# A change to a kernel

A Trainium2 kernel in raw Bass. Each change is traced through the code before it is run; then its result is given, and at the end why.

## The inputs

From the reference program:

~~~python
D_MODEL = 1024
BATCH = 1
SEQ = 1024
DEPTH = 1
DEC_BATCH = 8
DEC_SEQ = 1
PAST_LEN = 512
PAGE_SIZE = 128
D_MIX = D_MODEL
D_GROUP = D_MIX // 4
HEAD_DIM = D_GROUP // 4
H_FOX = D_GROUP // HEAD_DIM
H_NSA = D_GROUP // HEAD_DIM
G_NSA = 2
H_MEM = D_GROUP // HEAD_DIM
D_FOX = H_FOX * HEAD_DIM
D_NSA = H_NSA * HEAD_DIM
D_POOL = D_GROUP
D_MEMX = H_MEM * HEAD_DIM
KV_NSA = G_NSA * HEAD_DIM
POOL_WINDOWS = (2, 4, 8, 16)
N_POOL_GROUPS = len(POOL_WINDOWS)
POOL_GW = D_POOL // N_POOL_GROUPS
POOL_BUF = max(POOL_WINDOWS) - 1
N_MEM = 256
NSA_BLOCK = 64
NSA_TOPN = 16
NSA_WINDOW = 512
NSA_CMP_HID = 256
Q_BLOCK = 128
FGT_BIAS_MEAN = 3.0
RMS_EPS = 1e-6
NEG_INF = -1e30
FORCE_SCORE = 1e4
D_IN = 3 * D_FOX + H_FOX + D_NSA + 6 * KV_NSA + 3 * H_NSA + D_POOL + D_MEMX + D_MIX
kernel_name = "hymba_fox_nsa_pool_decoder_step"
F32 = jnp.float32
_drawn_inputs = setup_inputs
def setup_inputs(seed: int = 0) -> dict:
    key = jax.random.key(seed)
    k = jax.random.split(key, 24)
    n_pages = PAST_LEN // PAGE_SIZE
    n_used = DEC_BATCH * n_pages
    n_phys = n_used + max(1, n_used // 4)
    w_buf = min(NSA_WINDOW, PAST_LEN)
    def nrm(kk, shape, s=1.0):
        return s * jax.random.normal(kk, shape, F32)
    return {
        "x_prompt": nrm(k[0], (BATCH, SEQ, D_MODEL)),
        "x_sample": nrm(k[1], (DEC_BATCH, DEC_SEQ, D_MODEL)),
        "cache_fox_kv": nrm(k[2], (DEPTH, n_phys, PAGE_SIZE, 2, H_FOX, HEAD_DIM)),
        "cache_fox_lf": jax.nn.log_sigmoid(FGT_BIAS_MEAN + nrm(k[3], (DEPTH, n_phys, PAGE_SIZE, H_FOX))),
        "cache_nsa_kv": nrm(k[4], (DEPTH, n_phys, PAGE_SIZE, 4, G_NSA, HEAD_DIM)),
        "state_nsa_win": nrm(k[5], (DEPTH, DEC_BATCH, w_buf, 2, G_NSA, HEAD_DIM)),
        "state_pool": nrm(k[6], (DEPTH, DEC_BATCH, POOL_BUF, D_POOL)),
        "cache_mem_kv": nrm(k[7], (DEPTH, DEC_BATCH, N_MEM, 2, H_MEM, HEAD_DIM)),
        "page_table": jax.random.permutation(k[8], n_phys)[:n_used].reshape(DEC_BATCH, n_pages).astype(jnp.int32),
        "mem_prompt": nrm(k[9], (BATCH, N_MEM, D_MODEL)),
        "norm_g": 1.0 + nrm(k[10], (DEPTH, D_MODEL), 0.05),
        "w_in": nrm(k[11], (DEPTH, D_MODEL, D_IN), D_MODEL ** -0.5),
        "b_fgt": FGT_BIAS_MEAN + nrm(k[12], (DEPTH, H_FOX), 0.5),
        "nsa_pe": nrm(k[13], (DEPTH, 2, NSA_BLOCK, HEAD_DIM), 0.1),
        "nsa_w1": nrm(k[14], (DEPTH, 2, NSA_BLOCK * HEAD_DIM, NSA_CMP_HID), (NSA_BLOCK * HEAD_DIM) ** -0.5),
        "nsa_w2": nrm(k[15], (DEPTH, 2, NSA_CMP_HID, HEAD_DIM), (NSA_CMP_HID / 2.0) ** -0.5),
        "pool_w": nrm(k[16], (DEPTH, N_POOL_GROUPS, POOL_GW, POOL_GW), POOL_GW ** -0.5),
        "pool_scale": 1.0 + nrm(k[17], (DEPTH, D_POOL), 0.1),
        "w_mem_kv": nrm(k[18], (DEPTH, D_MODEL, 2 * D_MEMX), D_MODEL ** -0.5),
        "w_out": nrm(k[19], (DEPTH, D_MIX, D_MODEL), D_MIX ** -0.5),
        "final_g": 1.0 + nrm(k[20], (D_MODEL,), 0.05),
    }
def setup_inputs(seed=0):
    import zlib
    import numpy as np
    out = dict(_drawn_inputs(seed))
    spreads = {}
    factors = {'cache_fox_lf': 4.847, 'nsa_pe': 4.883}
    for name, (base, spread) in spreads.items():
        noise = np.random.default_rng([zlib.crc32(name.encode()), seed]).standard_normal(out[name].shape)
        drawn = base * np.exp(spread * noise) if base else spread * noise
        out[name] = jnp.asarray(drawn.astype(out[name].dtype))
    for name, factor in factors.items():
        out[name] = (out[name] * factor).astype(out[name].dtype)
    return out
~~~

## The kernel

This version passes the check below. Parts that the changes do not touch are left out, as marked.

~~~python
from contextlib import ExitStack
import concourse.bass as bass
from concourse import mybir
F32 = mybir.dt.float32
F32R = mybir.dt.float32r
BF16 = mybir.dt.bfloat16
I32 = mybir.dt.int32
ALU = mybir.AluOpType
ACT = mybir.ActivationFunctionType
AX = mybir.AxisListType
P = 128
D = 1024
# ... lines 13 to 16 left out
NQ = T // P
H = 4
DH = 64
# ... lines 20 to 53 left out
def attention_units():
    mem = [("mem", j, i2, 0, 4) for i2 in range(NQ // 2) for j in range(2)]
# ... lines 56 to 58 left out
    return mem, fox, sorted(nsa, key=lambda u: -u[4])
MEM_U, FOX_U, NSA_U = attention_units()
UNITS = MEM_U + FOX_U + NSA_U
G0 = [0]
for _u in UNITS:
    G0.append(G0[-1] + 2 * ((_u[4] + 3) // 4))
def groups(u):
    return [(G0[u] + n, e, c) for n, (e, c) in
            enumerate((e, c) for e in range(2) for c in range(0, UNITS[u][4], 4))]
# ... lines 68 to 85 left out
O_AT = {"fox": 0, "mem": 2, "sel": 4, "win": 4, "pool": 6}
CHUNK = [0, 1, 6, 7, 2, 3, 4, 5]
Q_AT = {"mem": 2, "fox": 0, "sel": 0, "win": 0}
K_AT = {"mem": 6, "fox": 4, "sel": 4, "win": 6}
PHASE = [(0, len(MEM_U)), (len(MEM_U), len(MEM_U) + len(FOX_U)), (len(MEM_U) + len(FOX_U), len(UNITS))]
ZK = AT["z", 3]
KEY_SLOT = {(i, c): 2 * i + c for i in range(4) for c in range(2)}
def score_bank(u, e):
    return 2 * e + (u % 2 if UNITS[u][4] <= 4 else 0)
# ... lines 95 to 100 left out
def build(nc, x_p, x_s, c_fox, c_lf, c_nsa, st_win, st_pool, c_mem, ptab, mem_p, norm_g, w_in, b_f, pe_, w1,
# ... lines 102 to 104 left out
    with ExitStack() as ctx:
# ... lines 106 to 120 left out
        PP = sb("PP", [P, 4 * 1024])
        OB = sb("OB", [P, 4096 + NJ * (R_ALL + 1)])
        ident = sb("ident", [P, P])
# ... lines 124 to 163 left out
        def sums_at(u):
            if UNITS[u][0] == "mem":
                return KW[:, u % 2 * 256:(u % 2 + 1) * 256], VW[:, 0:256]
            return XT[:, u % 2 * P:(u % 2 + 1) * P], XT[:, 512:512 + P]
        def turned_p(u, e, b, n):
            c = (0 if UNITS[u][0] == "mem" else 2 * TT) + e * 1024 + b * P
# ... lines 170 to 175 left out
        slope_row = OB[:, 7296:7424]
        FG = OB[:, 7424:7424 + (NQ + 1) * 16].rearrange("p (t c) -> p t c", t=NQ + 1)
        hh = HH[:, 0:KC * TT].rearrange("p (k t) -> p k t", k=KC)
        hl = HL[:, 0:KC * TT].rearrange("p (k t) -> p k t", k=KC)
        woh, wol = hh[:, :, 0:D], hl[:, :, 0:D]
        mth, mtl = hh[:, :, T - NMEM:T], hl[:, :, T - NMEM:T]
        TH = WH[:, :, :, :].rearrange("p s k c -> p (s k c)")
        TL = WL[:, :, :, :].rearrange("p s k c -> p (s k c)")
        nat = NAT[:, :].rearrange("p (t c) -> p t c", t=NQ)
        vw = VW[:, :].rearrange("p (t c) -> p t c", t=NQ)
        kw = KW[:, :].rearrange("p (t c) -> p t c", t=4)
        oT = OB[:, 0:8192].rearrange("p (c t) -> p c t", c=KC)
        FT = OB[:, 4096:4096 + NJ * (R_ALL + 1)].rearrange("p (j r) -> p j r", j=NJ)
        xr = OB[:, 0:4096].rearrange("p (s c) -> p s c", s=4)
        xn = OB[:, 4096:6144].rearrange("p (s c) -> p s c", s=2)
        gbc = OB[:, 6144:7168]
        def pair_slot(q):
            if q < 16:
                where = PP[:, q * 256:(q + 1) * 256]
            elif 20 <= q < 28:
                where = NAT[:, (q - 20) * 512 + 256:(q - 19) * 512]
            else:
                where = VW[:, q % 4 * 256:(q % 4 + 1) * 256]
            return where.rearrange("p (a c) -> p a c", a=2)
        w1s = PP[:, :].rearrange("p (s j e) -> p s j e", s=2, j=8)
        HS = KW[:, 0:2 * R_ALL].rearrange("p (a r) -> p a r", a=2)
        PS = ctx.enter_context(nc.psum_tensor("PS", [P, 8, 512], F32))
        def bk(i):
            return PS[:, i, :]
        def flat(b0, blocks):
            if blocks <= 4:
                return bk(b0)[:, 0:blocks * P]
            return PS[:, b0:b0 + 2, :].rearrange("p a c -> p (a c)")[:, 0:blocks * P]
        G2 = NAT[:, 0:2048].rearrange("p (s c) -> p s c", s=2)
        gf = NAT[:, 2048:3072]
        XN8 = XC[:, 80:88]
        def ft_cols(n):
            return FT[:, :, R_PROMPT:R_ALL].rearrange("p j (g b n) -> p b g n j", g=2, b=NB)[:, n]
        def ft_prompt(par, g):
            return FT[par * DH:(par + 1) * DH, :, g * NCB:(g + 1) * NCB].rearrange("p j n -> p n j")
        def xt_pairs(par, g):
            return XT[g * DH:(g + 1) * DH, 0:T].rearrange("p (n j r) -> p r n j", n=NCB, r=2)[:, par]
        def nat_place(what, j):
            return {"memk": (nat, P * j), "memv": (nat, 256 + P * j), "foxk": (nat, P * j),
                    "foxv": (nat, 256 + P * j), "kc": (nat, 0), "vc": (nat, P), "ks": (nat, 256),
                    "vs": (nat, 384), "kw": (kw, 0), "vw": (vw, 0)}[what]
        def nat_free(eng, m):
# ... lines 223 to 260 left out
        s_pv = sem("s_pv")
        s_rb = sem("s_rb")
        s_rt = sem("s_rt")
# ... lines 264 to 276 left out
        s_pair = [sem(f"s_pair{n}") for n in range(NB)]
# ... lines 278 to 352 left out
        def _(pe):
            mm, tr = nc.tensor.matmul, nc.tensor.transpose
# ... lines 355 to 368 left out
            def item(i):
# ... lines 370 to 378 left out
                for k in range(KC):
                    last = tr(bk(2 * (i % 2) + k // 4)[:, (k % 4) * P:(k % 4) * P + rows],
                              src[:, k * P:(k + 1) * P], ident[0:rows, 0:rows])
                last.then_inc(s_itT, 1)
            def passes(out, lhs, rhs, k):
                mm(out, lhs[0], rhs[0], start=(k == 0), stop=False)
                mm(out, lhs[0], rhs[1], start=False, stop=False)
                return mm(out, lhs[1], rhs[0], start=False, stop=(k == KC - 1))
# ... lines 387 to 416 left out
            def natural(m):
# ... lines 418 to 421 left out
                for side, tiles in enumerate(halves):
                    out = job_a() if side == 0 else job_d()
                    for n, t in enumerate(tiles):
                        if what == "memk":
                            last = tr(out[:, n * P:(n + 1) * P], AUG[:, 6 + TILES[m][1], t * P:(t + 1) * P], ident[:, :])
                        elif what == "foxk":
                            last = tr(out[:, n * P:(n + 1) * P], AUG[:, 4 + TILES[m][1], t * P:(t + 1) * P], ident[:, :])
                        elif what in ("ks", "kw"):
                            slot = {"ks": 4, "kw": 6}[what]
                            for a in range(2):
                                last = tr(out[:, n * P + a * DH:n * P + a * DH + DH],
                                          AUG[0:DH, slot + a, t * P:(t + 1) * P], ident[0:DH, 0:DH])
                        else:
                            last = tr(out[:, n * P:(n + 1) * P], XT[:, t * P:(t + 1) * P], ident[:, :])
                    last.then_inc(s_TA if side == 0 else s_TD, 1)
            def scores(u):
                what, j, i, k0, nk = UNITS[u]
                done = u - 2 if nk <= 4 and u and UNITS[u - 1][4] <= 4 else u - 1
# ... lines 440 to 442 left out
                if what == "mem":
                    for a in range(2):
                        for e in range(2):
                            r = slice(e * DH, (e + 1) * DH)
                            last = mm(bk(score_bank(u, e))[:, a * NMEM:(a + 1) * NMEM],
# ... lines 448 to 455 left out
                for c, n, e in parts:
                    r = slice(e * DH, (e + 1) * DH)
                    mm(bk(score_bank(u, e) + c // 4)[:, 0:n * P], q[r, i * P:(i + 1) * P],
                       k[r, (k0 + c) * P:(k0 + c + n) * P], start=True, stop=False)
                for c, n, e in parts:
# ... lines 461 to 467 left out
                    last = mm(bk(score_bank(u, e) + c // 4)[:, 0:n * P], one, bias, start=False, stop=not inside[c])
                for c, n, e in parts:
                    for b in inside[c]:
                        last = mm(bk(score_bank(u, e) + c // 4)[:, (b - c) * P:(b - c + 1) * P], identb[:, :],
                                  masks[b][:, :], start=False, stop=(b == inside[c][-1]))
                last.then_inc(s_S, 1)
            def turn_p(u):
                pe.wait_ge(s_P, 2 * (u + 1))
                for g, e, c in groups(u):
                    if g >= 3:
                        pe.wait_ge(s_cD if g % 2 else s_cA, even(g - 2) if g % 2 else odd(g - 2))
                    for b in range(c, min(c + 4, UNITS[u][4])):
                        p0 = prob_slot(u) + e * 1024 + b * P
                        last = tr(bk(4 + g % 3)[:, (b - c) * P:(b - c + 1) * P], PP[:, p0:p0 + P], ident[:, :])
                    last.then_inc(s_pT, 1)
            def weigh_v(u):
                what, j, i, k0, nk = UNITS[u]
                pe.wait_ge(s_cD, even(G0[u + 1]))
                pe.wait_ge(s_cA, odd(G0[u + 1]))
                if u:
                    pe.wait_ge(s_on, u)
                wide = 2 if what == "mem" else 1
                for b in range(2 if what == "mem" else nk):
                    for e in range(2):
                        h, t = 2 * j + e, k0 + b
                        v = {"fox": nat[:, t, 256 + h * DH:256 + (h + 1) * DH],
                             "mem": nat[:, t, 256 + h * DH:256 + (h + 1) * DH],
                             "sel": nat[:, t, 384 + j * DH:384 + (j + 1) * DH],
                             "win": vw[:, t, j * DH:(j + 1) * DH]}[what]
                        if what == "mem":
                            p_ = turned_p(u, e, 0, 4).rearrange("p (a t c) -> p t a c", a=2, t=2)[:, b]
                        else:
                            p_ = turned_p(u, e, b, 1)
                        mm(bk(7)[e * DH:(e + 1) * DH, 0:wide * P], v, p_, start=(b == 0),
                           stop=(b == (1 if what == "mem" else nk - 1)))
                pe.wait_ge(s_rb, u + 1)
                for a in range(wide):
                    last = tr(bk(7)[:, (2 + a) * P:(3 + a) * P], sums_at(u)[0][:, a * P:(a + 1) * P], ident[:, :])
                last.then_inc(s_pv, 1)
# ... lines 507 to 518 stand in the diff
            def pair_job(n, kind):
                out = job_a() if n % 2 == 0 else job_d()
                pe.wait_ge(s_pair[n], 128 * (kind + 1))
                for a in range(2):
                    q = 16 * kind + 2 * n + a
                    for g in range(2):
                        last = tr(out[:, (2 * g + a) * P:(2 * g + a + 1) * P],
                                  pair_slot(q)[:, g, :], ident[:, :])
                last.then_inc(s_TA if n % 2 == 0 else s_TD, 1)
                mark["pair", kind, n] = (s_TA, nA[0]) if n % 2 == 0 else (s_TD, nD[0])
            def compress(kind):
                out = job_d()
                tr(out[:, 0:NJ], pes[:, kind, :], ident[64:96, 64:96]).then_inc(s_TD, 1)
                jobs_taken()
                pe.wait_ge(s_fta, kind + 1)
                pe.wait_ge(s_ftd, kind + 1)
                for c in range(4):
                    n = 4 * kind + c
                    pe.wait_ge(s_w1[n % 2], 16 * (n // 2 + 1))
                    for jj in range(8):
                        j = 8 * c + jj
                        for e in range(2):
                            last = mm(bk(e)[:, 0:R_ALL + 1], w1s[:, n % 2, jj, e * P:(e + 1) * P], FT[:, j, :],
                                      start=(j == 0), stop=(j == NJ - 1))
                    last.then_inc(s_w1u, 1)
            def compress_out(kind):
                pe.wait_ge(s_hs, kind + 1)
                if kind == 0:
                    out = job_a()
                    for a in range(2):
                        mm(out[0:DH, 0:R_PROMPT], W2[:, 0, a, :], HS[:, a, 0:R_PROMPT], start=(a == 0), stop=(a == 1))
                    for g in range(2):
                        c0 = R_PROMPT + g * NB * SCB
                        for a in range(2):
                            last = mm(out[g * DH:(g + 1) * DH, 64:64 + NB * SCB], W2[:, 0, a, :],
                                      HS[:, a, c0:c0 + NB * SCB], start=(a == 0), stop=(a == 1))
                    last.then_inc(s_TA, 1)
                else:
                    out = job_d()
                    for h in range(H):
                        g = h // 2
                        for a in range(2):
                            mm(out[32 * h:32 * h + NCB, h * DH:(h + 1) * DH], HS[:, a, g * NCB:(g + 1) * NCB],
                               W2[:, 1, a, :], start=(a == 0), stop=(a == 1))
                    for g in range(2):
                        c0 = R_PROMPT + g * NB * SCB
                        for a in range(2):
                            last = mm(out[0:NB * SCB, 256 + g * DH:256 + (g + 1) * DH], HS[:, a, c0:c0 + NB * SCB],
                                      W2[:, 1, a, :], start=(a == 0), stop=(a == 1))
                    last.then_inc(s_TD, 1)
            def gates():
                taken(6)
                out = job_d()
                for t in range(NQ + 1):
                    rows = NB if t == NQ else P
                    last = tr(out[0:rows, t * 16:(t + 1) * 16], XT[0:16, t * P:t * P + rows], ident[0:16, 0:16])
                last.then_inc(s_TD, 1)
            def forget_t():
                pe.wait_ge(s_lf, 1)
                for half in range(2):
                    out = job_d()
                    for t in range(4):
                        last = tr(out[0:H, t * P:(t + 1) * P], lf[:, 4 * half + t, :], ident[:, :])
                    last.then_inc(s_TD, 1)
            def cmp_scores():
# ... lines 584 to 586 left out
                for i in range(NQ):
                    for j in range(2):
                        for e in range(2):
                            r = slice(e * DH, (e + 1) * DH)
                            last = mm(out[e][:, (2 * i + j) * NCB:(2 * i + j + 1) * NCB],
                                      AUG[r, j, i * P:(i + 1) * P], KCa[r, j, :], start=True, stop=True)
                last.then_inc(s_TD, 1)
            def cmp_turn():
                pe.wait_ge(s_cm, 1)
                for half in range(2):
                    out = job_a() if half == 0 else job_d()
                    for t in range(4 * half, 4 * half + 4):
                        last = tr(out[:, (t % 4) * P:(t % 4 + 1) * P], PP[:, 1024 + t * P:1024 + (t + 1) * P], ident[:, :])
                    last.then_inc(s_TA if half == 0 else s_TD, 1)
            def cmp_out():
                jobs_taken()
                for j in range(2):
                    for half in range(2):
                        out = job_a() if half == 0 else job_d()
                        mm(out, PP[:, 3072 + j * P:3072 + (j + 1) * P], PP[:, 2048 + half * 512:2560 + half * 512],
                           start=True, stop=True).then_inc(s_TA if half == 0 else s_TD, 1)
            def pool_last(j):
                taken(21 + j)
                out = job_d()
                tr(out[0:15, 0:P], PP[:, j * 1056 + T:j * 1056 + T + 15], ident[:, :]).then_inc(s_TD, 1)
            def pool_map(j):
                pe.wait_ge(s_pd, j + 1)
                for half in range(2):
                    out = job_a() if half == 0 else job_d()
                    for a in range(2):
                        r = slice(a * DH, (a + 1) * DH)
                        last = mm(out[r, :], PLW[r, j, :], POOLD[r, j, half * 512:(half + 1) * 512], start=True,
                                  stop=True)
                    last.then_inc(s_TA if half == 0 else s_TD, 1)
            def sample_new():
                for q in range(2):
                    out = job_a() if q == 0 else job_d()
                    for n in range(4):
                        last = tr(out[0:NB, n * P:(n + 1) * P], VS[:, 4 * q + n, :], ident[:, :])
                    last.then_inc(s_TA if q == 0 else s_TD, 1)
                out = job_a()
                for n in range(8):
                    last = tr(out[0:NB, n * DH:(n + 1) * DH], KNs[:, n, :], ident[DH:P, DH:P])
                last.then_inc(s_TA, 1)
            JOBS = [("A", 0, [(pg, 0) for pg in range(4)]), ("D", 0, [(pg, 1) for pg in range(4)]),
                    ("A", 1, [(pg, 0) for pg in range(4)]), ("D", 2, [(pg, 0) for pg in range(4)]),
                    ("A", 3, [(pg, a) for a in range(2) for pg in range(2)])]
            def keys_t(b):
                for jn, (side, br, blocks) in enumerate(JOBS):
# ... lines 636 to 647 left out
                    for n, (pg, a) in enumerate(blocks):
                        last = tr(out[:, n * P:(n + 1) * P], ring[:, br, pg * width + a * P:pg * width + a * P + P],
                                  ident[:, :])
                    last.then_inc(s_TA if side == "A" else s_TD, 1)
            def key_scores(b):
# ... lines 653 to 655 left out
                mm(PS[0:32, 0, :], QZF[:, 0, b, :], KT[0], start=first, stop=False)
                mm(PS[32:64, 0, :], QZN[:, b, :], KT[2], start=first, stop=end)
                mm(PS[64:96, 0, :], QZN[:, b, :], KT[3], start=first, stop=end)
                for a in range(2):
                    mm(PS[96:128, 0, 0:256], QZM[:, a, b, :], KT[4][:, a * 256:(a + 1) * 256],
                       start=(first and a == 0), stop=(end and a == 1))
                last = mm(PS[0:32, 0, :], QZF[:, 1, b, :], KT[1], start=False, stop=end)
                last.then_inc(s_sS, 1)
            def sample_keys():
# ... lines 665 to 677 left out
                for b in range(NB):
                    for a in range(2):
                        mm(PS[0:32, 4, 0:1], QZF[:, a, b, :], KNF[:, a, b:b + 1], start=(b == 0 and a == 0),
                           stop=(b == NB - 1 and a == 1))
                for b in range(NB):
                    mm(PS[32:64, 4, 0:1], QZN[:, b, :], KNS[:, b:b + 1], start=(b == 0), stop=(b == NB - 1))
                for b in range(NB):
                    mm(PS[64:96, 4, 0:1], QZN[:, b, :], KNW[:, b:b + 1], start=(b == 0), stop=(b == NB - 1))
                for b in range(NB):
                    last = mm(PS[0:32, 5, 0:SCB], QZN[:, b, :], KCs[:, b * SCB:(b + 1) * SCB], start=(b == 0),
                              stop=(b == NB - 1))
                last.then_inc(s_sS, 1)
            def sample_values():
# ... lines 691 to 695 left out
                for pg in range(NPG):
                    last = tr(out[:, pg * P:(pg + 1) * P], X[:, pg * P:(pg + 1) * P], ident[:, :])
                last.then_inc(s_TA, 1)
                out = job_d()
                tr(out[0:NB, 0:P], XN8[:, :], ident[:, :])
                tr(out[0:NB * SCB, P:P + 32], XC[0:32, 16:16 + NB * SCB], ident[0:32, 0:32]).then_inc(s_TD, 1)
                pe.wait_ge(s_psd, 1)
                out = job_a()
                for j in range(2):
                    last = tr(out[:, j * NB:(j + 1) * NB], PSUMS[:, j * P:(j + 1) * P], ident[0:NB, 0:NB])
# ... lines 706 to 708 left out
                for j in range(2):
                    for a in range(2):
                        last = mm(out[a * DH:(a + 1) * DH, j * NB:(j + 1) * NB], PLW[a * DH:(a + 1) * DH, j, :],
                                  PLT[a * DH:(a + 1) * DH, j, :], start=True, stop=True)
                last.then_inc(s_TD, 1)
            def values(b):
# ... lines 715 to 719 left out
                for pg in range(NPG):
                    for br, width, npg in ((0, 256, NPG), (1, P, NPG), (2, P, NPG), (3, 256, 2)):
                        if pg == 0:
                            pe.wait_ge(s_kv[br], (64 if br in (0, 1) else 16) * (NB + b + 1))
                        if pg >= npg:
                            continue
                        last = mm(PS[32 * br:32 * br + 32, 6 + p % 2, b % 2 * 256:b % 2 * 256 + width],
                                  PTs[:, pg, 32 * br:32 * br + 32], v_ring[br][:, pg * width:(pg + 1) * width],
                                  start=(pg == 0), stop=(pg == npg - 1))
                        if pg == npg - 1:
                            last.then_inc(s_vr, 1)
            def values_new():
                pe.wait_ge(s_ve, 3)
                mm(PS[0:32, 6, 0:256], PTn[:, 0:32], VNEW[:, 0:256], start=True, stop=True)
                mm(PS[32:64, 6, 0:P], PTn[:, 32:64], VNEW[:, 4 * P:5 * P], start=True, stop=False)
                mm(PS[32:64, 6, 0:P], PTc[:, :], VCs[:, :], start=False, stop=True)
                mm(PS[64:96, 6, 0:P], PTn[:, 64:96], VNEW[:, 5 * P:6 * P], start=True, stop=True).then_inc(s_vn, 1)
            def values_turn():
                pe.wait_ge(s_vt, 1)
                mm(bk(7)[0:DH, 0:96], OACC[:, :], SELM[:, :], start=True, stop=True).then_inc(s_vo, 1)
# ... lines 740 to 763 left out
            for step, n in STEPS:
# ... lines 765 to 780 left out
                elif step == "attend":
# ... lines 782 to 788 left out
                    else:
                        taken(20)
                        pe.wait_ge(s_kb, 1)
                        attend(len(MEM_U) + len(FOX_U), len(UNITS))
# ... lines 793 to 821 left out
        def _(act):
# ... lines 823 to 834 left out
            def copy(out, in_, scale=None):
                if scale is None:
                    return act1(out, in_, ACT.Copy)
                return act1(out, in_, ACT.Copy, scale=scale)
# ... lines 839 to 849 left out
            def hi(i):
# ... lines 851 to 853 left out
                dst = mth[:, :, i * P:(i + 1) * P] if i < 2 else hh[:, :, (i - 2) * P:(i - 2) * P + rows]
                copy(dst, src).then_inc(s_hi, 1)
            def take(m):
# ... lines 857 to 862 left out
                if what == "gate":
                    act.wait_ge(s_TD, mark["natural", 3][1])
                    copy(cut(XT[0:16, :]), PS[0:16, 3 * s:3 * s + 3, 0:CH]).then_inc(s_eva, 1)
                elif what == "z":
                    act1(cut(AUG[:, j, :]), PS[:, 3 * s:3 * s + 3, 0:CH], ACT.Silu).then_inc(s_eva, 1)
                elif what == "memk":
                    copy(AUG[0:DH, 6 + j, 0:NMEM], bk(4 + s)[0:DH, 0:NMEM]).then_inc(s_eva, 1)
                elif what == "memv":
# ... lines 871 to 873 left out
                    copy(XT[0:DH, 0:NMEM], bk(4 + s)[0:DH, 0:NMEM]).then_inc(s_eva, 1)
                elif what in QNI:
                    copy(QNs[:, QNI[what] + 2 * j, :], news, SCALE)
                    copy(cut(AUG[0:DH, 2 + j if what == "memq" else j, :]), src, SCALE).then_inc(s_eva, 1)
                elif what in KNI:
                    slot = {"foxk": 4 + j, "ks": 4, "kw": 6}[what]
                    copy(KNs[:, KNI[what] + 2 * j, :], news)
                    if what != "foxk":
                        copy(cut(AUG[DH:P, slot, :]), src)
                    copy(cut(AUG[0:DH, slot, :]), src).then_inc(s_eva, 1)
                else:
                    copy(VS[0:DH, VSI[what, j], :], news)
                    if what == "pool":
                        copy(cut(PP[0:DH, j * 1056 + 15:j * 1056 + 15 + TT]), src).then_inc(s_eva, 1)
                    else:
                        xt_free(act, m)
                        copy(cut(XT[0:DH, :]), src).then_inc(s_eva, 1)
            def hi_part(t):
                cols = NB if t == NQ else P
                act.wait_ge(s_g, t + 1)
                if t >= 2:
                    act.wait_ge(s_y, t - 1)
                gg = G2[:, t % 2, :].rearrange("p (k c) -> p k c", k=KC)[:, :, 0:cols]
                hv = TH[:, (1 - t % 2) * 1024:(2 - t % 2) * 1024].rearrange("p (k c) -> p k c", k=KC)[:, :, 0:cols]
                copy(hv, gg).then_inc(s_gh, 1)
            def out_hi(j0, j1):
                for j in range(j0, j1):
                    act.wait_ge(s_wo[j % 4], 16 * (j // 4 + 1))
                    copy(woh[:, :, j * P:(j + 1) * P], wo_raw(j)).then_inc(s_woh, 1)
            def take_chunk(m, c):
                if c == 2:
                    act.wait_ge(s_proj, m + 1)
                else:
                    act.wait_ge(s_zp, 2 * (m - ZK) + c + 1)
                act1(AUG[:, TILES[m][1], c * CH:(c + 1) * CH], bk(1 + c)[:, 0:CH],
                     ACT.Silu).then_inc(s_eva if c == 2 else s_zt, 1)
            def natural(m):
                what, j, _ = TILES[m]
                out = job()
                nat_free(act, m)
                n = {"memk": 1, "memv": 1, "kw": 2}.get(what, 4)
# ... lines 915 to 921 stand in the diff
                            if u >= 2:
                                act.wait_ge(s_pT, G0[u - 1])
                            c, nk = prob_slot(u) + e * 1024, UNITS[u][4]
                            if UNITS[u][0] == "mem":
                                for a in range(2):
                                    k = 4 * (u % 4) + 2 * e + a
                                    last = act1(PP[:, c + a * NMEM:c + (a + 1) * NMEM],
                                                bk(score_bank(u, e))[:, a * NMEM:(a + 1) * NMEM], ACT.Exp,
                                                bias=stat[:, k:k + 1], accum_out=stat[:, 16 + k:17 + k])
                            else:
                                k = 4 * (u % 4) + e
                                last = act1(PP[:, c:c + nk * P], flat(score_bank(u, e), nk), ACT.Exp,
                                            bias=stat[:, k:k + 1], accum_out=stat[:, 16 + k:17 + k])
                            last.then_inc(s_P, 1)
                    if u0 <= u - 1 < u1:
                        for g, e, c in groups(u - 1):
                            if g % 2:
                                n = min(4, UNITS[u - 1][4] - c)
                                act.wait_ge(s_pT, g + 1)
# ... lines 941 to 950 stand in the diff
            const(bfb[:, :], b_f.partition_broadcast(P))
            const(pes[:, :, :], pe_[0].rearrange("k (j r) d -> j k (r d)", r=2))
            const(W2[:, :, :, :], w2[0].rearrange("k (a p) d -> p k a d", p=P))
            const(PLW[:, :, :], pool_w[0].rearrange("(j a) c e -> (a c) j e", a=2))
            for a in range(2):
                const(PLS[a * DH:(a + 1) * DH, :, :],
                      pool_s.rearrange("o (j a e) -> o a j e", a=2, e=DH)[:, a].partition_broadcast(DH))
            for step, n in STEPS:
                if step == "item":
                    if n < 9:
                        square(n + 2)
                    hi(n)
                elif step == "project":
                    take(n)
                elif step == "natural":
                    natural(n)
                elif step == "pair" and n % 2 == 0:
                    out = job()
                    if n >= 8:
                        act.wait_ge(s_w1u, 4)
                    done(copy(ft_cols(n % 8), out.rearrange("p (g n j) -> p g n j", g=2, n=8)))
# ... lines 972 to 979 left out
                elif step == "compress":
# ... lines 981 to 983 left out
                    for par in range(2):
                        last = copy(ft_prompt(par, 0), xt_pairs(par, 0))
                    last.then_inc(s_fta, 1)
                    act.wait_ge(s_w1u, 4 * (n + 1))
                    for a in range(2):
                        link(copy(peb[:, a:a + 1], bk(a)[:, R_ALL:R_ALL + 1]))
# ... lines 990 to 992 left out
                elif step == "compressed":
                    if n == 0:
                        out = job()
                        for r in (slice(0, DH), slice(DH, P)):
                            copy(KCa[r, :, :], out[0:DH, 0:R_PROMPT].rearrange("p (g n) -> p g n", g=2))
                        done(copy(KCs[:, :], out[:, 64:64 + NB * SCB]))
# ... lines 999 to 1001 left out
                elif step == "cmp_turn":
                    out = job()
                    done(copy(PP[:, 2048:2560], out))
                elif step == "cmp_out":
                    for j in range(2):
                        out = job()
                        done(copy(oT[:, O_AT["sel"] + j, 0:512], out))
                elif step == "pool_map":
                    out = job()
                    done(copy(oT[:, O_AT["pool"] + n, 0:512], out))
                elif step == "sample_new":
                    out = job()
                    act.wait_ge(s_nst, 80)
                    done(copy(VNEW[:, 0:512], out[0:NB, :]))
                    out = job()
                    done(copy(KNEW, out[0:NB, :]))
                elif step == "sample_keys":
                    act.wait_ge(s_qz, 1)
                    for i in range(4):
                        for c in range(3):
                            take_chunk(ZK + i, c)
                            b = KEY_SLOT.get((i, c))
                            if b is not None:
                                for k in (0, 2, 4):
# ... lines 1026 to 1029 left out
                                    done(copy(KT[k], out))
                elif step == "sample_values":
# ... lines 1032 to 1041 left out
                    done(copy(PTs.rearrange("p g r -> p (g r)"), out))
                    hi_part(0)
                    out = job()
                    done(copy(PLT.rearrange("p j b -> p (j b)"), out[:, 0:2 * NB]))
# ... lines 1046 to 1060 left out
        def _(dve):
# ... lines 1062 to 1132 left out
            def natural(m):
# ... lines 1134 to 1137 left out
                dst, c = nat_place(what, j)
                done(v.tensor_copy(dst[:, n:2 * n, c:c + P], out[:, 0:n * P].rearrange("p (t c) -> p t c", c=P)))
            def negmax(u):
                nk = UNITS[u][4]
                dve.wait_ge(s_S, u + 1)
                for e in range(2):
                    if UNITS[u][0] == "mem":
# ... lines 1145 to 1151 left out
            def spread_sums(u):
                what, j, i, _, _ = UNITS[u]
                n = 4 if what == "mem" else 2
# ... lines 1155 to 1157 left out
                if u >= 2:
                    dve.wait_ge(s_pv, u - 1)
                link(v.reciprocal(r, stat[:, 16 + k:16 + k + n]))
                if what == "mem":
                    v.tensor_copy(sums_at(u)[0].rearrange("p (a e d) -> p e a d", a=2, e=2),
                                  r.rearrange("p (e a) -> p e a", e=2).unsqueeze(3)
                                  .to_broadcast([P, 2, 2, DH])).then_inc(s_rb, 1)
                    return
                if what != "fox":
                    g = H + 6 * j + (1 if what == "sel" else 2)
                    link(v.tensor_tensor(r, r, fga[:, i, g:g + 4:3], ALU.mult))
                v.tensor_copy(sums_at(u)[0].rearrange("p (e d) -> p e d", e=2),
                              r.unsqueeze(2).to_broadcast([P, 2, DH])).then_inc(s_rb, 1)
            def norm(u):
                what, j, i, _, _ = UNITS[u]
                w = 2 * P if what == "mem" else P
                dst = oT[:, O_AT[what] + j, i * w:(i + 1) * w]
                dve.wait_ge(s_rt, u + 1)
                if what in ("mem", "fox"):
                    v.tensor_tensor(dst, bk(7)[:, 0:w], sums_at(u)[1], ALU.mult).then_inc(s_on, 1)
                    return
                part = XT[:, 640 + u % 2 * P:640 + (u % 2 + 1) * P]
                v.tensor_tensor(part, bk(7)[:, 0:P], sums_at(u)[1], ALU.mult).then_inc(s_on, 1)
# ... lines 1181 to 1187 stand in the diff
                        spread_sums(u - 1)
                        for g, e, c in groups(u - 1):
                            if g % 2 == 0:
                                n = min(4, UNITS[u - 1][4] - c)
                                dve.wait_ge(s_pT, g + 1)
# ... lines 1193 to 1200 stand in the diff
                U = PP[:, j * 1056:j * 1056 + 15 + T]
                A, B = NAT[:, 2048:2048 + 15 + T], PP[:, 2112:2112 + 15 + T]
                n = 15 + T
                def add(out, a, lo_, shift, rows=slice(0, P)):
                    link(v.tensor_tensor(out[rows, lo_:n], a[rows, lo_:n], a[rows, lo_ - shift:n - shift], ALU.add))
                add(A, U, 1, 1)
                if j == 0:
                    add(B, A, 3, 2, slice(DH, P))
                    parts = ((0, A, 2), (1, B, 4))
                else:
                    add(B, A, 3, 2)
                    add(A, B, 7, 4)
                    add(B, A, 15, 8, slice(DH, P))
                    parts = ((0, A, 8), (1, B, 16))
                for a, S_, w in parts:
                    r = slice(a * DH, (a + 1) * DH)
                    v.scalar_tensor_tensor(out=POOLD[r, j, 16:T], in0=S_[r, 31:n], scalar=1.0 / w, in1=U[r, 31:n],
                                           op0=ALU.mult, op1=ALU.subtract)
                    link(v.tensor_tensor(POOLD[r, j, 0:16], S_[r, 15:31], rcnt[r, j, :], ALU.mult))
                    last = v.tensor_tensor(POOLD[r, j, 0:16], POOLD[r, j, 0:16], U[r, 15:31], ALU.subtract)
# ... lines 1221 to 1259 left out
            for step, n in STEPS:
# ... lines 1261 to 1277 left out
                elif step == "gates":
                    dve.wait_ge(s_pc, 2)
                    dve.wait_ge(s_cst, 96)
                    link(v.tensor_tensor(slope_row, slope_row, ident[:, :], ALU.mult))
# ... lines 1282 to 1430 left out
                elif step == "sample_values":
                    link(v.tensor_reduce(MH[:, :], ident[:, :].rearrange("p (q h) -> p h q", h=H), AX.X, ALU.add))
# ... lines 1433 to 1439 left out
                    perm = ident[:, :].rearrange("p (r b a o) -> p r o a b", r=4, b=NB, a=2)
# ... lines 1441 to 1529 left out
        def _(pool):
# ... lines 1531 to 1536 left out
            link(g.memset(ident[:, :], 0.0))
            link(g.affine_select(out=ident[:, :], in_=ident[:, :], compare_op=ALU.not_equal, fill=1.0, base=0,
# ... lines 1539 to 1567 left out
            link(g.tensor_copy(identb[:, :], ident[:, :]))
# ... lines 1569 to 1597 left out
            for n, pattern in enumerate(([[8, 128], [0, 8]], [[0, 128], [1, 8]])):
                link(g.iota(KBF[0:64, n, :], pattern=pattern, base=0, channel_multiplier=0,
                            allow_small_or_imprecise_dtypes=True))
                for r in (slice(0, 32), slice(32, 64)):
                    link(g.tensor_scalar(KBF[r, n, :], KBF[r, n, :], ident[r, r.start + n:r.start + n + 1], None, ALU.mult))
# ... lines 1603 to 1611 left out
        def _(sp):
# ... lines 1613 to 1622 left out
            def load_w(m):
                if m >= 2:
                    sp.wait_ge(s_split, m - 1)
                if m == AT["gate", 0]:
                    for dst, c, sem_ in ((slice(0, H), C_F, s_w[m % 2]), (slice(H, 16), C_G, s_wg)):
                        sp.dma_start(WR[:, m % 2, :, dst],
                                     win[:, c:c + dst.stop - dst.start].rearrange("(k p) c -> p k c", p=P)).then_inc(sem_, 16)
                    return
                what, _, c = TILES[m]
                src = (w_mem[0] if what in ("memk", "memv") else win)[:, c:c + P]
                sp.dma_start(WR[:, m % 2, :, :], src.rearrange("(k p) c -> p k c", p=P)).then_inc(s_w[m % 2], 16)
            def page(i):
                return sp.value_load(ptb[0:1, bass.ds(i, 1)], min_val=0, max_val=c_fox.shape[1] - 1)
            def load_pair(q):
                kind, n, half = q // 16, (q % 16) // 2, q % 2
                if q == 0:
                    sp.wait_ge(s_on, PHASE[0][1])
                if q == 20:
                    sp.wait_ge(s_nst, 32)
                if q >= 28:
                    sem_, val = mark["pair", 1, (q - 28) // 2]
                    sp.wait_ge(sem_, val)
                for a in range(2):
                    pg = page(NPG * n + 2 * half + a)
                    for g in range(2):
                        src = c_nsa[0, bass.ds(pg, 1), :, kind, g, :].rearrange("o (j r) d -> (o j) r d", r=2)
                        dst = pair_slot(q)[a * DH:(a + 1) * DH, g, :].rearrange("p (r d) -> p r d", r=2)
                        sp.dma_start(dst, src).then_inc(s_pair[n], 16)
            def load_w1(n):
                kind, c = n // 4, n % 4
                if n >= 2:
                    sp.wait_ge(s_w1u, n - 1)
                src = w1[0, kind, c * 1024:(c + 1) * 1024, :].rearrange("(j p) e -> p j e", p=P)
                sp.dma_start(w1s[:, n % 2, :, :], src).then_inc(s_w1[n % 2], 16)
            def store_nat(dst, what):
                sp.dma_start(dst, what).then_inc(s_nst, 16)
            def jobs_done(step, n):
                a, d = mark[step, n]
                sp.wait_ge(s_fA, a)
                sp.wait_ge(s_fD, d)
            sp.dma_start(ptb[:, :], ptab.rearrange("(o b) n -> o (b n)", o=1)).then_inc(s_pt, 16)
            for i in range(4):
                load_x(i)
            load_w(0)
            load_w(1)
            for i, m in zip(range(4, 11), (2, 3, 4, 5, None, None, None)):
                load_x(i)
                if m is not None and m < 4:
                    load_w(m)
            load_w(4)
            load_w(5)
            load_w(6)
# ... lines 1675 to 1732 left out
            sp.wait_ge(s_on, len(UNITS))
# ... lines 1734 to 1737 left out
            def load_lf(b):
                for pg in range(NPG):
                    pn = page(NPG * b + pg)
                    sp.dma_start(LFP[pg * NB + b:pg * NB + b + 1, :],
                                 c_lf[0, bass.ds(pn, 1)].rearrange("o t h -> o (t h)")).then_inc(s_lfp, 16)
# ... lines 1743 to 1746 left out
            def pages(b):
                return [page(b * NPG + pg) for pg in range(NPG)]
            def load_kv(b, br, kv, pn, slots):
                if br in (0, 1):
                    for pg in range(NPG):
                        if br == 0:
                            dst = slots[0][:, pg * 256:(pg + 1) * 256]
                            src = c_fox[0, bass.ds(pn[pg], 1), :, kv, :, :].rearrange("o t h d -> (o t) (h d)")
                        else:
                            dst = slots[1][:, pg * P:(pg + 1) * P]
                            src = c_nsa[0, bass.ds(pn[pg], 1), :, 2 + kv, :, :].rearrange("o t g d -> (o t) (g d)")
                        sp.dma_start(dst, src).then_inc(s_kv[br], 16)
                elif br == 2:
                    src = st_win[0, bass.ds(b, 1), :, kv, :, :].rearrange("o (t p) g d -> p (o t) (g d)", p=P)
                    sp.dma_start(slots[2][:, 0:512].rearrange("p (t c) -> p t c", t=4), src).then_inc(s_kv[2], 16)
                else:
                    src = c_mem[0, bass.ds(b, 1), :, kv, :, :].rearrange("o (t p) h d -> p (o t) (h d)", p=P)
# ... lines 1764 to 1771 left out
            for pg in range(NPG):
                sp.dma_start(LFT[:, pg * P:(pg + 1) * P],
                             LFR[pg * NB:(pg + 1) * NB, :].rearrange("b (h t) -> b h t", h=H)).then_inc(s_sd, 16)
            sp.dma_start(LFT[:, PAST:PAST + 1], lf[0:NB, NQ, :]).then_inc(s_sd, 16)
            for dst, c in ((GC[32:64, 0:1], 1), (GC[64:96, 0:1], 2), (GC[0:32, 1:2], 0)):
                sp.dma_start(dst, fga[0:NB, NQ, H + c:16:3]).then_inc(s_sd, 16)
# ... lines 1778 to 1864 left out
def kernel(**inputs):
# ... lines 1866 to 1870 left out
    for name in _INS:
        a = np.ascontiguousarray(inputs[name])
        arrays[f"in_{name}"] = a
        args.append(nc.dram_tensor(f"in_{name}", a.shape, mybir.dt.from_np(a.dtype), kind="ExternalInput").ap())
    for i, shape in enumerate(_OUTS):
        args.append(nc.dram_tensor(f"out_{i}", shape, F32, kind="ExternalOutput").ap())
# ... lines 1877 to 1879 left out
~~~

## The check

Each version is built for the chip and then run in the instruction-level simulator with its race detector on. The run must end, and the outputs must be finite and agree with the reference within bounds. A version can fail by a data race, a semaphore race, a deadlock, NaN or inf, wrong values, a read of memory that it has not written, or a refusal by the build. The simulator fills memory that was never written with NaN and refuses most reads of bytes that still belong to an earlier tile.

## Change 1, to the kernel above

~~~diff
--- before.py
+++ after.py
@@ -507,12 +507,13 @@
             def attend(u0, u1):
                 pe.wait_ge(s_fA, nA[0])
                 pe.wait_ge(s_fD, nD[0])
-                for u in range(u0, u1 + 1):
+                for u in range(u0, u1 + 2):
                     if u < u1:
                         scores(u)
-                    if u0 <= u - 1:
+                    if u0 <= u - 1 < u1:
                         turn_p(u - 1)
-                        weigh_v(u - 1)
+                    if u - 2 >= u0:
+                        weigh_v(u - 2)
                 pe.wait_ge(s_on, u1)
                 pe.wait_ge(s_cD, even(G0[u1]))
                 pe.wait_ge(s_cA, odd(G0[u1]))
@@ -915,7 +916,7 @@
                 dst, c = nat_place(what, j)
                 copy(dst[:, 0:n, c:c + P], out[:, 0:n * P].rearrange("p (t c) -> p t c", c=P)).then_inc(s_fA, 1)
             def attend(u0, u1):
-                for u in range(u0, u1 + 1):
+                for u in range(u0, u1 + 2):
                     if u < u1:
                         for e in range(2):
                             act.wait_ge(s_nm, 2 * u + e + 1)
@@ -941,10 +942,10 @@
                                 if u - 2 >= u0:
                                     act.wait_ge(s_pv, u - 1)
                                 copy(turned_p(u - 1, e, c, n), bk(4 + g % 3)[:, 0:n * P]).then_inc(s_cA, 1)
-                    if u - 1 >= u0:
-                        w = 2 * P if UNITS[u - 1][0] == "mem" else P
-                        act.wait_ge(s_pv, u)
-                        copy(sums_at(u - 1)[1][:, 0:w], bk(7)[:, 2 * P:2 * P + w]).then_inc(s_rt, 1)
+                    if u - 2 >= u0:
+                        w = 2 * P if UNITS[u - 2][0] == "mem" else P
+                        act.wait_ge(s_pv, u - 1)
+                        copy(sums_at(u - 2)[1][:, 0:w], bk(7)[:, 2 * P:2 * P + w]).then_inc(s_rt, 1)
             def const(dst, src):
                 act.dma_start(dst, src).then_inc(s_cst, 16)
             act.dma_start(gbc, norm_g.partition_broadcast(P)).then_inc(s_gb, 16)
@@ -1181,7 +1182,7 @@
                 dve.wait_ge(s_on, u + 1)
                 link(v.tensor_tensor(dst, dst, part, ALU.add))
             def attend(u0, u1):
-                for u in range(u0, u1 + 1):
+                for u in range(u0, u1 + 2):
                     if u < u1:
                         negmax(u)
                     if u0 <= u - 1 < u1:
@@ -1193,8 +1194,8 @@
                                 if u - 2 >= u0:
                                     dve.wait_ge(s_pv, u - 1)
                                 v.tensor_copy(turned_p(u - 1, e, c, n), bk(4 + g % 3)[:, 0:n * P]).then_inc(s_cD, 1)
-                    if u - 1 >= u0:
-                        norm(u - 1)
+                    if u - 2 >= u0:
+                        norm(u - 2)
             def pool_mean(j):
                 dve.wait_ge(s_eva, 22 + j)
                 dve.wait_ge(s_nst, 80)
~~~

### Trace

Step 1. The hunks in order.
- PE `attend`: the trip range grows by one. `turn_p(u - 1)` gains the bound `< u1`, and `weigh_v` moves from unit u-1 to unit u-2. It touches banks 4-6 (turned P), bank 7, and s_P, s_pT, s_cA, s_cD, s_on, s_rb, s_pv.
- ACT `attend`, range: one more trip.
- ACT `attend`, tail: the bank 7 to `sums_at(...)[1]` copy moves to unit u-2, waiting `s_pv >= u - 1` and raising s_rt.
- DVE `attend`, range: one more trip.
- DVE `attend`, tail: `norm` moves to unit u-2, waiting s_rt and raising s_on.
- The printed copies into `turned_p(u - 1, ...)` keep their guard `if u - 2 >= u0` with a wait for `s_pv >= u - 1` on both engines.

Step 2. Range ends. With u0=0 and u1=8 (MEM_U has NQ//2 * 2 units; the half loops show eight query tiles), u runs 0..9. At u=8 no scores are issued, `turn_p(7)` and `weigh_v(6)` run. At u=9 only `weigh_v(7)` runs, with ACT's tail and DVE's `norm(7)`. The closing `pe.wait_ge(s_on, u1)` asks for 8, which norm(0..7) supplies. Every unit is handled exactly once on all three engines.

Step 3. Mem phase, first trips. Each mem unit has nk=4, so G0 grows by 2 and unit v owns groups 2v and 2v+1.
- u=0: PE scores(0), DVE negmax(0), ACT exp(0) twice, s_P=2.
- u=1: PE scores(1), `turn_p(0)` groups 0 and 1, no bank wait since g<3. DVE does spread_sums(0) and copies group 0; ACT copies group 1. The guard `u - 2 >= u0` is false, so neither waits for s_pv.
- u=2: PE scores(2), `turn_p(1)` groups 2 and 3. Group 3 waits for `s_cA if even` reversed by parity: g=3 is odd, so it waits `s_cD >= even(1)`, i.e. the copy of group 0, done at u=1. Then `weigh_v(0)` waits for the copies of groups 0 and 1 and s_rb 1, and raises s_pv to 1. DVE's copy of group 2 waits `s_pv >= 1`, which that `weigh_v(0)` supplies.

So with two-group units, does the moved product block anything? PE passes `turn_p(1)` first and then issues `weigh_v(0)`, which needs nothing from unit 1. The trip runs.

Step 4. Mem phase, middle trip u=5. `turn_p(4)` uses groups 8 and 9, waiting for copies of groups 5 (unit 2) and 6 (unit 3). The copy of group 6 happened in DVE trip 4 after `s_pv >= 3`, supplied by `weigh_v(2)` in PE trip 4. That is ahead of `turn_p(4)` in PE order. `weigh_v(3)` waits `s_on >= 3`, supplied by norm(2) in DVE trip 4. spread_sums(4) waits `s_pv >= 3`. All are earlier, so there is no cycle here.

Step 5. Buffers in the mem phase. `sums_at(u)[0]` has two halves; spread_sums(u-1) overwrites the half of unit u-3 after `s_pv >= u - 2`, which counts weigh_v(u-3). `sums_at(u)[1]` is single: ACT writes it for unit u-2 after s_pv = u-1, and that product was issued only after `s_on >= u-2`, hence after norm(u-3) read it. Bank 7 is guarded by the same s_on wait. `turned_p` is single, guarded by the s_pv wait in front of each copy. The stat slots repeat every four units: negmax(u) follows spread_sums(u-4) in DVE order, and exp(u)'s accumulator follows negmax(u) through s_nm. These accesses keep a semaphore between writer and reader.

Step 6. Units with more than four key blocks. `G0` adds `2 * ((nk + 3) // 4)`, so nk of 5..8 gives four groups, two per e. The lines that list the fox and NSA units are left out, but `bk(...+ c // 4)`, `flat` spanning two banks, the test `nk <= 4` in `score_bank`, and 1024 columns of P per e (8 blocks) are all built for such units; causal rows over eight tiles reach nk=8. All G0 entries are even.

Step 7. Run such a unit v = u-1 with base group b = G0[v], where v is not the first of its phase. The PE trip u issues scores(u), then `turn_p(v)`:
- groups b, b+1, b+2 go to three different banks, because `bk(4 + g % 3)` has only three;
- group b+3 reuses group b's bank. Since b+3 is odd, the wait is `s_cD >= even(b+1)`, which counts the even groups 0..b. It therefore demands that DVE has copied group b of this same unit.

For example b=16 gives g=19, bank 4+1=5, the bank of group 16, and even(17)=9 copies, the ninth being group 16.

Step 8. Who makes that copy? DVE trip u reaches `v.tensor_copy(turned_p(u - 1, e, c, n), ...)` for group b only after `dve.wait_ge(s_pv, u - 1)`, because u-2 >= u0. The value u-1 counts units 0..u-2, so it needs `last.then_inc(s_pv, 1)` of `weigh_v(u - 2)`.

In the new PE order `weigh_v(u - 2)` stands after `turn_p(u - 1)` in trip u. PE is held inside `turn_p(u - 1)` at group b+3, waiting for DVE; DVE is held waiting for PE's later instruction. In the old order that product had already been issued in trip u-1. The waits close a cycle: PE(g=b+3) → DVE copy(b) → s_pv of u-2 → PE after g=b+3.

Step 9. Can another path break the cycle? s_pv is raised only at the end of `weigh_v` in the printed code, and a PE semaphore wait in the stream precedes everything after it; the queue's LDWEIGHTS pull-ahead does not issue the later increment. ACT cannot help either: its odd copies of this unit carry the same s_pv wait. The guard is false only for the first unit of a phase, so that one alone escapes.

Step 10. Ranking. The mem phase (units 0..7) runs through, with its buffers ordered. The first four-group unit that is not first in its phase stalls PE, DVE and ACT on every schedule; no race or wrong value was found earlier in the printed lines. The forecast is a deadlock, reached in the fox phase or at latest in the NSA phase.

Verdict before the run: it deadlocks (chance of passing: 3 in 100).

### Result

The version deadlocked.

~~~text
DeadlockException: Deadlock detected!
simulate(): machine quiescent with 15 timeline(s) still parked — deadlock:
  Core 0: DVE waits for PE, PE waits for DVE.
  The program has branches, so an instruction said to be still to come may never run.
  Core 0: DVE is stuck at I-7160 (TensorCopy, kernel.py:1196): s_pv (Sem136) is 8 and must be >= 9. PE I-1392 (Matmult, kernel.py:505) would add 1, but comes 21 instructions after I-1368, where PE is stuck; 47 more instructions would add to it.
  Core 0: PE is stuck at I-1368 (Matmult, kernel.py:481): s_cD (Sem134) is 10 and must be >= 11. DVE I-7160 (TensorCopy, kernel.py:1196) would add 1, but DVE is stuck at it; 69 more instructions would add to it.
  Core 0: SP is stuck at I-9514 (DMACopy, kernel.py:1657): s_on (Sem139) is 8 and must be >= 24. DVE I-7165 (TensorTensor, kernel.py:1178) would add 1, but comes 3 instructions after I-7160, where D
~~~

## Trying a fix

Steps 7 and 8 found it: with u=10, DVE's s_pv 8 below 9 lacks `weigh_v(8)`, while PE's s_cD 10 below 11 is group 23's wait in `turn_p(9)` for group 20's copy. The SP line, where the message is cut, follows. A product issued before the next turn supplies the missing increment.

~~~diff
--- before.py
+++ after.py
@@ -511,8 +511,8 @@
                     if u < u1:
                         scores(u)
+                    if u - 2 >= u0:
+                        weigh_v(u - 2)
                     if u0 <= u - 1 < u1:
                         turn_p(u - 1)
-                    if u - 2 >= u0:
-                        weigh_v(u - 2)
                 pe.wait_ge(s_on, u1)
                 pe.wait_ge(s_cD, even(G0[u1]))
~~~

`weigh_v(u - 2)` needs only the copies and `spread_sums(u - 2)` of trip u-1, and `norm(u - 3)` from that trip, all reachable. It then raises s_pv to u-1 before `turn_p(u - 1)` can block. The product still trails by one trip, and every count and buffer guard stays. The remaining risk is a hidden fault in the fox or NSA units, which never ran to their end, or in left-out lines; it weighs little. Chance of passing: 92 in 100.

The patched version passed the check.

The run confirms that the new order in `attend` ends the stall and that no race or wrong value follows it; a chip was not tried. The patch cures the fault, and every wait and count stays. The product still stands one trip later than in the starting kernel, with `scores(u)` now between a unit's turn and its product. Given up is turning unit u-1 ahead of the product of u-2.

## Why change 1 failed

The rule comes from the code: a wait cannot be met by an increment that stands, in another engine's stream, behind a wait that itself needs an instruction placed after the first wait. The message confirms it.

In the starting kernel the product of each unit was issued in the same trip as its turn, so it already stood ahead of the next unit's turn when the copies asked for it.

A chip would hang too (not run). The Trainium skill's page on debugging hangs names unsatisfiable semaphore waits as a cause, and its TensorE page lets only LDWEIGHTS move ahead, so the later increment cannot fire.

The trace in hindsight. The trace's forecast was right, and by the real cause. Steps 7 and 8 decided it.

Step 7's example does not fit the unit it is offered for: "For example b=16 gives g=19" stands under a unit that is not first in its phase. G0[8] = 16, so b=16 belongs to unit 8, the first fox unit, whose guard `u - 2 >= u0` is false at u=9. The stall needs b=20, g=23 and `even(21)` = 11.

Step 6 rested on the left-out lists of fox and NSA units. The message's s_cD count fits four groups in each of units 8 and 9. It also settles the phase that step 10 left open: the fox phase, at its second unit. The patched version bears the cause out by passing with only the two calls exchanged.

To carry over. When a software pipeline is delayed by one stage, compare the order of the delayed producer with waits earlier in its own engine's trip, and run it for a unit past the first of its phase whose groups outnumber the rotating banks, so that a bank is reused within one unit.
